# A change to a kernel

A Trainium2 kernel in raw Bass. Each change is traced through the code before it is run; then its result is given, and at the end why.

## The inputs

From the reference program:

~~~python
D_MODEL = 2048
BATCH = 1
SEQ = 256
DEPTH = 1
DEC_BATCH = 1
DEC_SEQ = 32
PAST_LEN = 128
CHUNK = 64
D_CONV = 1024
CONV_WIDTH = 31
N_HEADS = 16
N_KV_HEADS = 4
HEAD_DIM = 64
GROUP = N_HEADS // N_KV_HEADS
D_ATTN = N_HEADS * HEAD_DIM
KV_DIM = N_KV_HEADS * HEAD_DIM
D_MIX = D_CONV + D_ATTN
IN_COLS = 2 * D_CONV + D_ATTN + 2 * KV_DIM
ROT_DIM = HEAD_DIM // 4
ROPE_THETA = 500000.0
WINDOW = 128
WINDOW_CHUNKS = WINDOW // CHUNK
N_MEM = 256
MEM_HEADS = 4
MEM_HEAD_DIM = 128
D_MEM = MEM_HEADS * MEM_HEAD_DIM
PEER_HEADS = 8
N_KEYS = 128
N_EXPERTS = N_KEYS * N_KEYS
PEER_DK = 256
PEER_TOPK = 16
PEER_BLOCK = 256
EPS = 1e-6
NEG = -1e30
kernel_name = "hymba_conformer_swa_peer_stream_step"
~~~

The reference program's inputs, by name, type and shape:

~~~text
x_prompt: float32 [1, 256, 2048]
x_sample: float32 [1, 32, 2048]
mem_prompt: float32 [1, 256, 2048]
cache_conv: float32 [1, 1, 30, 1024]
cache_swa_k: float32 [1, 1, 128, 4, 64]
cache_swa_v: float32 [1, 1, 128, 4, 64]
cache_mem_k: float32 [1, 1, 256, 4, 128]
cache_mem_v: float32 [1, 1, 256, 4, 128]
norm_mix_g: float32 [1, 2048]
w_in: float32 [1, 2048, 3584]
conv_dw_w: float32 [1, 31, 1024]
conv_dw_b: float32 [1, 1024]
conv_ln_g: float32 [1, 1024]
conv_ln_b: float32 [1, 1024]
swa_sinks: float32 [1, 16]
w_out: float32 [1, 2048, 2048]
norm_cross_g: float32 [1, 2048]
norm_mem_g: float32 [1, 2048]
w_cq: float32 [1, 2048, 512]
w_ck: float32 [1, 2048, 512]
w_cv: float32 [1, 2048, 512]
w_co: float32 [1, 512, 2048]
norm_ffn_g: float32 [1, 2048]
peer_wq: float32 [1, 2048, 2048]
peer_subkeys: float32 [1, 8, 2, 128, 128]
peer_u: float32 [1, 16384, 2048]
peer_v: float32 [1, 16384, 2048]
norm_final_g: float32 [2048]
~~~

## The kernel

This version passes the check below. Parts that the changes do not touch are left out, as marked.

~~~python
from contextlib import ExitStack, contextmanager
import concourse.bass as bass
import numpy as np
from concourse import mybir
F32 = mybir.dt.float32
F32R = mybir.dt.float32r
U32 = mybir.dt.uint32
ALU = mybir.AluOpType
ACT = mybir.ActivationFunctionType
AX = mybir.AxisListType
ds = bass.ds
P = 128
D = 2048
DT = D // P
NP_, NS = 256, 32
N = NP_ + NS
MEM = 256
CONV = 1024
CT = CONV // P
# ... lines 20 to 24 left out
HD = 64
# ... lines 26 to 29 left out
K16 = 16
# ... lines 31 to 37 left out
RAW = 4
# ... lines 39 to 49 left out
XROW_IT, HST_IT, TURN_S = 29, 30, 1
XROW_EVAC, HST_EVAC = 4 * XROW_IT + TURN_S + 1, 4 * HST_IT + TURN_S + 1
NA = 32
NU = NP_ - NA
UNITS, HEADS = 18, 8
GROUP = P // NA
GROUPS = HEADS // GROUP
PICKS_A = GROUPS * K16
SAMPLE_UNIT, SAMPLE_PAIR = 16, 8
PAIR_ORDER = (0, 1, 4, 2, 5, 3, 6, 7, 8)
PICKS = 32
DC = D // 512
PQ_PARTS = {3: (0, 0), 4: (0, 1), 5: (1, 0), 6: (1, 1), 8: (2, 0), 9: (2, 1), 10: (3, 0), 11: (3, 1), 14: (8, 0)}
# ... lines 63 to 88 stand in the diff
BLK = 8
NBLK = 128 // BLK
C_ID, C_ONE, C_IOTA, C_ROT, C_COS, C_SIN, C_TOK = 0, 128, 256, 384, 512, 800, 1088
# ... lines 92 to 97 stand in the diff
    def done(self, ins, by=1):
        ins.then_inc(self.sem, by)
        self.n += by
    def wait(self, back=0):
        self.eng.wait_ge(self.sem, self.it + self.n - back)
    @contextmanager
    def loop(self, i, start, end, per):
# ... lines 105 to 108 left out
        self.n, self.it = n0 + per * (end - start), 0
# ... lines 110 to 124 left out
def cross_units():
    units = []
    for t in range(3):
        for hp in range(2):
            units.append(dict(t=t, hp=hp, rows=P if t < 2 else NS, subs=2, nk=MEM, pieces=[(0, P, 0), (P, P, 1)]))
    return units
def build(nc, dr):
    swa, cross = swa_units(), cross_units()
    ctx = ExitStack()
    with ctx:
        def sb(where, name, shape, dt=F32):
            return where.enter_context(nc.sbuf_tensor(name, shape, dt))
        def sem(name):
            return ctx.enter_context(nc.semaphore(name))
        cst = sb(ctx, "cst", [P, C_W])
        par = sb(ctx, "par", [P, Q_W])
        negsink = sb(ctx, "negsink", [P, 12])
        eps = sb(ctx, "eps", [P, 1])
        hT = sb(ctx, "hT", [P, DT, N])
        with ExitStack() as o:
# ... lines 145 to 152 stand in the diff
        with ExitStack() as o:
            memsq, memT = sb(o, "memsq", [P, DT, MEM]), sb(o, "memT", [P, DT, MEM])
        wh = sb(ctx, "wh", [P, RAW, DT, P], F32R)
        root = sb(ctx, "root", [P, N])
        rstd = sb(ctx, "rstd", [P, 2, N])
        with ExitStack() as o:
            xs = sb(o, "xs", [P, DT, NS])
        sqsum = sb(ctx, "sqsum", [P, N])
        sqt = sb(ctx, "sqt", [P, N])
        eidx = sb(ctx, "eidx", [P, PICKS], U32)
        gsp, hs, asp = sb(ctx, "gsp", [P, PICKS]), sb(ctx, "hs", [P, 2, PICKS]), sb(ctx, "asp", [P, PICKS])
        e = ExitStack()
        with e:
            mkvT = sb(e, "mkvT", [P, 8, MEM])
            mvtok = sb(e, "mvtok", [P, 2, MH * P])
            with ExitStack() as o:
# ... lines 169 to 186 left out
            with ExitStack() as o:
                sb(o, "over_B", [P, 2 * DT * N])
                with ExitStack() as o1:
                    xg = sb(o1, "xg", [P, DT, N])
                with ExitStack() as o1:
# ... lines 192 to 194 left out
                    with ExitStack() as o2:
# ... lines 196 to 198 left out
                    with ExitStack() as o2:
                        qcT = sb(o2, "qcT", [P, MH, N])
        u = ExitStack()
        with u:
# ... lines 203 to 208 stand in the diff
                sb(o, "over_operand_C", [P, 2304])
                skT = sb(o, "skT", [P, 16, NKEYS])
            with ExitStack() as o:
                ring_a0 = sb(o, "ring_a0", [P, D])
                xrow_a = sb(o, "xrow_a", [P, D])
            sb(u, "over_skT", [P, 4928])
            tv = sb(u, "tv", [P, UNITS, K16])
            gij = sb(u, "gij", [P, 3, UNITS, K16])
            den = sb(u, "den", [P, 2])
            cell, cellf = sb(u, "cell", [P, 2, HEADS, K16], U32), sb(u, "cellf", [P, 2, K16])
            expert, gsum = sb(u, "expert", [P, 2, HEADS, K16]), sb(u, "gsum", [P, 2, HEADS, K16])
            same = sb(u, "same", [P, 2, HEADS, K16])
            own_rows, packed = sb(u, "own_rows", [P, 2, HEADS, K16], U32), sb(u, "packed", [P, 2, GROUPS, K16], U32)
            hs_a = sb(u, "hs_a", [P, 2, PICKS_A])
            blk = sb(u, "blk", [P, 2, K16], U32)
            sb(u, "over_block", [P, 1296 - 3 * 256 - 256 - 2 * PICKS_A - 2 * PICKS_A])
            hbg = sb(u, "hbg", [P, 8, NU])
            sb(u, "over_ah", [P, 8 * NA])
            v12 = sb(u, "v12", [P, 2, K16])
            i12 = sb(u, "i12", [P, 2, K16], U32)
            i12f = sb(u, "i12f", [P, 2, K16])
            cand = sb(u, "cand", [P, K16, K16])
# ... lines 231 to 236 stand in the diff
            sb(u, "over_al0", [P, 960])
            hsum = sb(u, "hsum", [P, 2, 2, NU])
            with ExitStack() as o:
                ring_a1 = sb(o, "ring_a1", [P, D])
            with ExitStack() as o:
# ... lines 242 to 248 stand in the diff
            hin, hin_a = sb(v, "hin", [P, BLK, NU]), sb(v, "hin_a", [P, BLK, NA])
            gin = sb(v, "gin", [P, BLK, NP_])
            ah = sb(v, "ah", [P, 2, BLK, NP_], F32R)
            sb(v, "over_hbg", [P, 64])
            al = sb(v, "al", [P, 2, BLK, NP_], F32R)
        acc = ctx.enter_context(nc.psum_tensor("acc", [P, 4, 512], F32))
        mis = ctx.enter_context(nc.psum_tensor("mis", [P, 4, 512], F32))
# ... lines 256 to 258 left out
        sinks = par[:, Q_SINK:Q_SINK + 12]
        banks = [[tile[:, c, :] for c in range(DC)] for tile in (acc, mis)]
        spare = hT[:].rearrange("p a n -> p (a n)")
        part3, sres = spare[0:NS, 0:D], spare[0:NS, D:2 * D]
        ssq, sroot, srstd, stmp = sqt[:, 0:16], sqt[:, 16:20], sqt[:, 20:24], sqt[:, 24:28]
        def bcast(ap, n, axis):
            return ap.unsqueeze(axis).broadcast_to(list(ap.shape[:axis]) + [n] + list(ap.shape[axis:]))
# ... lines 266 to 273 left out
        split_hi, split_lo = sem("split_hi"), sem("split_lo")
# ... lines 275 to 285 left out
        def att_sems(tag):
            names = ("score", "negmax", "prob", "norm", "turned", "turnout", "value", "valhi", "vallo")
            return {n: sem(f"{tag}_{n}") for n in names}
# ... lines 289 to 292 left out
        eidx_ready, xs_ready, xrow_turned, xrow_out = sem("eidx_ready"), sem("xs_ready"), sem("xrow_turned"), sem("xrow_out")
        pick_in = [sem("pick_in0"), sem("pick_in1")]
        dot_done, sgelu_done, sact_ready, vsum_done = sem("dot_done"), sem("sgelu_done"), sem("sact_ready"), sem("vsum_done")
        hst_turned, hst_copied, hst_out, hst_in = sem("hst_turned"), sem("hst_copied"), sem("hst_out"), sem("hst_in")
        res_turned, part_in, part_sum = sem("res_turned"), sem("part_in"), sem("part_sum")
        routed, exp_done = sem("routed"), sem("exp_done")
# ... lines 299 to 305 stand in the diff
        hg_in, prod_done, ah_done, act_ready = sem("hg_in"), sem("prod_done"), sem("ah_done"), sem("act_ready")
        pv_done, fin_in = sem("pv_done"), sem("fin_in")
        fin_sq, fin_sum, fin_root, y_ready, ys_ready = sem("fin_sq"), sem("fin_sum"), sem("fin_root"), sem("y_ready"), sem("ys_ready")
# ... lines 309 to 314 left out
        def swa_scores(k, un):
            lo, t0, g = un["lo"], un["t0"], un["g"]
            rows = slice(lo, lo + HD)
            if un["kind"] == "prompt":
                k0, nk = un["keys"]
                return [(mis[:, k % 2, 256 * j:256 * j + nk],
                         qch[rows, un["q0"] // CHUNK, t0 + 2 * j:t0 + 2 * j + 2, :].rearrange("p t q -> p (t q)"),
# ... lines 322 to 329 left out
        def swa_result(un):
            rows, t = slice(un["lo"], un["lo"] + HD), 8 + un["t0"]
# ... lines 332 to 351 left out
        def _(sp):
            sp.dma_start(par[:], dr["par"]).then_inc(par_in, 16)
# ... lines 354 to 373 left out
            for b in range(NBLK):
# ... lines 375 to 378 left out
                sp.dma_start(dr["G"][b].rearrange("p j n -> p (j n)").rearrange("p (a c) -> p a c", a=4), bcast(zero[:], 4, 1)).then_inc(zero_out, 16)
            sp.dma_start(dr["ha"].rearrange("p j n -> p (j n)").rearrange("p (a c) -> p a c", a=8), bcast(zero[:], 8, 1)).then_inc(zero_out, 16)
# ... lines 381 to 392 left out
            for n in range(120, 128):
                sp.wait_ge(slot_used, U0 + n - RAW + 1)
                sp.dma_start(raw[:, n % 4], dr["u"][n]).then_inc(raw_in[n % 4], 16)
                if n == 121:
                    sp.wait_ge(h_out, 32)
                    sp.wait_ge(routed, 1)
                    sp.wait_ge(h_a_out, 16 * PICKS_A)
# ... lines 400 to 438 left out
        def _(act):
# ... lines 440 to 443 left out
            def split(dst, src, gain):
                act.activation(dst, src, ACT.Copy, scale=gain).then_inc(split_hi, 1)
            def one(ap):
                return ap.rearrange("p a n -> p (a n)")
# ... lines 448 to 462 left out
            def glu_iteration(i, first=False, last=False):
                for s in range(4):
                    if not (last and s >= 4 - AHEAD):
                        hi_next(GLU0, i, s)
                    if last:
                        for t in range(4 * s, 4 * s + 4):
                            act.activation(xg[:, t, :], hT[:, t, :], ACT.Copy, scale=par[:, Q_GMIX + t:Q_GMIX + t + 1]).then_inc(xg_ready, 1)
# ... lines 470 to 494 left out
            def attention(A, hooks):
                S, units, n = A["sems"], A["units"], len(A["units"])
                for k in range(n + 4):
# ... lines 498 to 509 left out
                    if 0 <= k - 4 < n:
                        act.wait_ge(S["value"], k - 3)
                        dh, _, src = A["result"](units[k - 4])
# ... lines 513 to 531 left out
            def ln_rootf():
                act.wait_ge(ln_var, 1)
                act.activation(root[:], acc[:, 1, 0:N], ACT.Sqrt, bias=eps[:, 0:1], scale=1.0 / CONV).then_inc(ln_root, 1)
            def conv_silu(t0, t1):
                act.wait_ge(ln_scaled, 1)
                for t in range(t0, t1):
                    act.activation(y[:, t, :], y[:, t, :], ACT.Silu, bias=par[:, Q_LB + t:Q_LB + t + 1],
                                   scale=par[:, Q_LG + t:Q_LG + t + 1]).then_inc(silu_done, 1)
            def conv_hi(t0, t1):
                for t in range(t0, t1):
                    act.wait_ge(silu_done, t + 1)
                    act.activation(xh[:, t, :], y[:, t, :], ACT.Copy).then_inc(split_hi, 1)
# ... lines 544 to 549 left out
            act.wait_ge(split_lo, DT + CT)
# ... lines 551 to 587 left out
            def normal_hi():
                for j in range(DT):
                    if j % 4 == 0:
                        act.wait_ge(xn_ready, j // 4 + 1)
                        if j < 12:
# ... lines 593 to 599 stand in the diff
                rows = slice(NS * (h % 4), NS * (h % 4) + NS)
                act.activation(stok[:, h:2 * HEADS:HEADS, s % 2, :], mis[:, s % 2, 0:2 * P].rearrange("p (t c) -> p t c", t=2), ACT.Copy)
                act.activation(stok[rows, SAMPLE_UNIT + h // 4, s % 2, :], mis[rows, s % 2, 2 * P:3 * P], ACT.Copy).then_inc(pq_out, 1)
            def softmax_exp(pair):
                act.wait_ge(top_ready, PAIR_ORDER.index(pair) + 1)
                act.activation(gij[:, 0, 2 * pair:2 * pair + 2, :], gij[:, 0, 2 * pair:2 * pair + 2, :], ACT.Exp).then_inc(exp_done, 1)
            def pack_rows(pair):
                act.wait_ge(own_ready, pair + 1)
                for h in (2 * pair, 2 * pair + 1):
                    q, a = h % GROUP, h // GROUP
                    act.dma_start(packed[NA * q:NA * q + NA, :, a, :], own_rows[P - NA:P, :, h, :]).then_inc(packed_in, 16)
# ... lines 611 to 628 left out
            def half_evac(q):
# ... lines 630 to 633 left out
                act.activation(hsum[:, q % 2], acc[:, c:c + 2, NU:2 * NU], ACT.Copy).then_inc(half_out, 1)
            act.sem_inc(gelu_done, 1)
            def row_evac(to, c, count):
                if c == 0:
                    act.wait_ge(xrow_turned, count)
                act.activation(to[:, 512 * c:512 * c + 512], mis[:, c, :], ACT.Copy).then_inc(xrow_out, 1)
            def hst_evac(s):
                if s == 0:
                    act.wait_ge(hst_turned, 1)
                act.activation(hst[0:NS, 512 * s:512 * s + 512], mis[0:NS, s, :], ACT.Copy).then_inc(hst_copied, 1)
            def four_times(count):
                act.wait_ge(xs_ready, count)
                act.activation(xs4[:], bcast(xs[:], P // NS, 2), ACT.Copy).then_inc(xs4_ready, 1)
            def gelu_a(c):
                at = slice(A_CHUNK * c, A_CHUNK * c + A_CHUNK)
                act.wait_ge(dot_a_done, A_CHUNK * c + A_CHUNK)
                act.activation(hs_a[:, 1, at], hs_a[:, 0, at], ACT.Gelu).then_inc(gelu_a_done, 1)
            def u_hook(n):
# ... lines 652 to 657 left out
                if n in PACK:
                    pack_rows(PACK[n])
                if n == 1:
                    four_times(1)
                if n == 4 * XROW_IT - 1:
# ... lines 663 to 673 stand in the diff
                    act_hi(0, 0)
            u_iteration(0, gelu=False, hook=u_hook)
            def act_hi(b, r):
# ... lines 677 to 701 left out
            def final_root(n, rows):
                act.activation(sroot[0:rows, n:n + 1], ssq[0:rows, 12 + n:13 + n], ACT.Sqrt, bias=eps[0:rows, 0:1],
                               scale=1.0 / D).then_inc(fin_root, 1)
# ... lines 705 to 715 left out
        def _(dve):
            own = Own(dve, dve_own)
            def lo_next(base, i, s, stride=4):
                n = s + AHEAD
                dve.wait_ge(hi_done, slot_no(base, i, s, stride) + AHEAD + 1)
                dve.tensor_tensor(wl[:, n % 4], raw[:, n % 4], wh[:, n % 4].bitcast(F32), ALU.subtract).then_inc(lo_done, 1)
            def slot_ready(base, i, s, stride=4):
                dve.wait_ge(slot_used, slot_no(base, i, s, stride) + 1)
            def split(dst, src, gain, hi, count):
                dve.wait_ge(split_hi, count)
                dve.scalar_tensor_tensor(dst, src, gain, hi.bitcast(F32), ALU.mult, ALU.subtract).then_inc(split_lo, 1)
            def one(ap):
                return ap.rearrange("p a n -> p (a n)")
            def norm_recip(n, src, cols=N):
# ... lines 730 to 732 left out
                own.wait(0)
                own.done(dve.tensor_scalar(t, src[:, 0:cols], 1.0 / D, EPS, ALU.mult, ALU.add))
                for _ in range(2):
                    own.wait(0)
                    own.done(dve.tensor_tensor(t, t, r, ALU.mult))
                own.wait(0)
                own.done(dve.tensor_scalar(t, t, -0.5, 1.5, ALU.mult, ALU.add))
                own.wait(0)
# ... lines 741 to 746 left out
            for t in range(DT):
                if t == 4:
                    dve.wait_ge(hi_done, 1)
                    dve.tensor_tensor(wl[:, 0], raw[:, 0], wh[:, 0].bitcast(F32), ALU.subtract).then_inc(lo_done, 1)
                split(xl[:, t, :], hT[:, t, :], par[:, Q_GMIX + t:Q_GMIX + t + 1], xh[:, t, :], t + 1)
            dve.wait_ge(hi_done, 2)
            dve.tensor_tensor(wl[:, 1], raw[:, 1], wh[:, 1].bitcast(F32), ALU.subtract).then_inc(lo_done, 1)
            def conv(ct, first, n0, n1):
                for n in range(n0, n1):
                    a = n % 2
                    if n == 31:
                        own.wait(0)
                        dve.tensor_tensor(one(y[:, ds(ct, 1), 0:NP_]), cacc[:, 0, 0:NP_], cacc[:, 1, 0:NP_], ALU.add)
                        dve.tensor_tensor(one(y[:, ds(ct, 1), NP_:N]), cacc[:, 0, S0:YW], cacc[:, 1, S0:YW], ALU.add).then_inc(conv_dve, 1)
# ... lines 761 to 763 left out
                    if n >= 2:
                        own.wait(1)
# ... lines 766 to 773 left out
            def glu_iteration(i, with_conv, first=False, last=False):
                for s in range(4):
# ... lines 776 to 780 left out
                    if s % 2 == 0:
                        if not (first and s == 0):
                            dve.wait_ge(sig_done, 2 * i + s // 2)
                        dve.tensor_tensor(gsb[:, 0, :], acc[:, s, 0:N], rstd[:, 1, :], ALU.mult).then_inc(gate_done, 1)
                        dve.wait_ge(gate_done, 2 * i + s // 2 + 1)
                        dve.sem_inc(acc_free, 1)
                    else:
# ... lines 788 to 790 left out
                        dve.tensor_tensor(one(glu[:, ds(ct, 1), HIST + S0:XW]), acc[:, s, NP_:N], gsb[:, 2, NP_:N], ALU.mult).then_inc(acc_free, 1)
# ... lines 792 to 822 left out
            def rope(n):
# ... lines 824 to 833 left out
                own.wait(0)
# ... lines 835 to 839 left out
            def attention(A, hooks):
                S, units, n = A["sems"], A["units"], len(A["units"])
                for k in range(n + 4):
# ... lines 843 to 848 left out
                    if k < n:
# ... lines 850 to 857 left out
                        own.wait(0)
                        if A is SWA:
                            c = un["sink"]
                            own.done(dve.scalar_tensor_tensor(small[:, r, 2:2 + m], small[:, r, 0:m], -A["scale"], negsink[:, c:c + m], ALU.mult, ALU.min))
                            own.wait(0)
                            dve.tensor_tensor(small[:, r, 4:4 + m], small[:, r, 2:2 + m], sinks[:, c:c + m], ALU.add).then_inc(S["negmax"], 1)
                        else:
                            dve.tensor_scalar(small[0:R, r, 2:2 + m], small[0:R, r, 0:m], -A["scale"], None, ALU.mult).then_inc(S["negmax"], 1)
                    if 0 <= k - 1 < n:
# ... lines 867 to 870 left out
                        if A is SWA:
                            own.done(dve.tensor_tensor(tot, tot, small[0:R, r, 8:8 + m], ALU.add))
                            own.wait(0)
                        own.done(dve.reciprocal(small[0:R, r, 10:10 + m], tot))
                        own.wait(0)
# ... lines 876 to 879 left out
            def ln_center():
                dve.wait_ge(ln_stat, 1)
                dve.tensor_scalar(sqt[:], acc[:, 0, 0:N], 1.0 / CONV, None, ALU.mult).then_inc(ln_mean, 1)
                dve.wait_ge(ln_mean, 1)
                dve.tensor_tensor(y[:], y[:], bcast(sqt[:], CT, 1), ALU.subtract).then_inc(ln_mean, 1)
            def ln_scale():
                dve.wait_ge(ln_root, 1)
                own.done(dve.reciprocal(sqsum[:], root[:]))
                own.wait(0)
                dve.wait_ge(ln_sq, 4)
                dve.tensor_tensor(y[:], y[:], bcast(sqsum[:], CT, 1), ALU.mult).then_inc(ln_scaled, 1)
            def conv_lo(t0, t1):
                for t in range(t0, t1):
                    dve.wait_ge(split_hi, DT + t + 1)
                    dve.tensor_tensor(xl[:, t, :], y[:, t, :], xh[:, t, :].bitcast(F32), ALU.subtract).then_inc(split_lo, 1)
# ... lines 895 to 905 left out
            def mem_evac(m):
                slot_ready(MEM0, 0, m)
                dve.tensor_tensor(mkvT[:, m, :], acc[:, 2 + m % 2, 0:MEM], rstd[:, 0, 0:MEM], ALU.mult).then_inc(acc_free, 1)
# ... lines 909 to 913 left out
            with dve.Fori(0, 4) as i:
                for s in range(4):
# ... lines 916 to 918 left out
                    dve.tensor_tensor(t, t, acc[:, s, 0:N], ALU.add).then_inc(acc_free, 1)
# ... lines 920 to 922 left out
            for s in range(4):
# ... lines 924 to 927 left out
                dve.tensor_tensor(qcT[:, s, :], acc[:, s, 0:N], rstd[:, 0, :], ALU.mult).then_inc(acc_free, 1)
            attention(CROSS, {})
            for s in range(4):
                lo_next(CO0, 0, s)
                for m in range(4 * s, 4 * s + 4):
# ... lines 933 to 936 left out
                    dve.tensor_tensor(hT[:, m, :], hT[:, m, :], acc[:, m % 4, 0:N], ALU.add).then_inc(co_free, 1)
                    dve.wait_ge(co_free, m + 1)
                    split(xl[:, m, :], hT[:, m, :], par[:, Q_GFFN + m:Q_GFFN + m + 1], xh[:, m, :], 2 * DT + CT + m + 1)
                dve.wait_ge(co_free, 4 * s + 4)
                dve.sem_inc(acc_free, 1)
            def pq(i, first):
                for s in range(4):
# ... lines 944 to 950 left out
                        dve.wait_ge(pq_score, 4 * i + s - 1)
                    dve.tensor_tensor(qp[:, s % 2, :], acc[:, s, 0:N], rstd[:, 1, :], ALU.mult).then_inc(acc_free, 1)
# ... lines 953 to 959 stand in the diff
                dve.nop(nofuse=True)
            def route(un, part):
# ... lines 962 to 998 left out
            def u_evac(q):
# ... lines 1000 to 1004 left out
                dve.tensor_tensor(hbg[:, c:c + 2, :], acc[:, c:c + 2, 0:NU], hsum[:, q % 2], ALU.add).then_inc(acc_free, 2)
            def softmax_top(pair):
                two = slice(2 * pair, 2 * pair + 2)
                own.wait(0)
                dve.tensor_tensor(gij[:, 0, two, :], tv[:, two, :], bcast(tv[:, two, 0], K16, 2), ALU.subtract).then_inc(top_ready, 1)
            def softmax_gates(pair):
                gates = gij[:, 0, 2 * pair:2 * pair + 2, :]
                dve.wait_ge(exp_done, PAIR_ORDER.index(pair) + 1)
                own.done(dve.tensor_reduce(den[:], gates, AX.X, ALU.add))
                own.wait(0)
                own.done(dve.reciprocal(den[:], den[:]))
                own.wait(0)
                own.done(dve.tensor_tensor(gates, gates, bcast(den[:], K16, 2), ALU.mult))
            def sample_picks():
                dve.scalar_tensor_tensor(eidx[:].rearrange("p (a r) -> p a r", a=2), gij[:, 1, SAMPLE_UNIT:UNITS, :], float(NKEYS),
                                         gij[:, 2, SAMPLE_UNIT:UNITS, :], ALU.mult, ALU.add).then_inc(eidx_ready, 1)
                own.wait(0)
                own.done(dve.tensor_copy(gsp[:].rearrange("p (a r) -> p a r", a=2), gij[:, 0, SAMPLE_UNIT:UNITS, :]))
            def head_cells(pair):
# ... lines 1024 to 1028 left out
                own.wait(1)
                own.done(dve.tensor_scalar(blk[:], blk[:], 3, None, ALU.logical_shift_right))
                own.wait(1)
                own.done(dve.scalar_tensor_tensor(cellf[:], j_, float(NP_), cellf[:], ALU.mult, ALU.add))
                own.wait(0)
                dve.scalar_tensor_tensor(cell[:, t, h:h + 2], blk[:], float((P - 1) * BLK * NP_), cellf[:], ALU.mult, ALU.add).then_inc(cells_ready, 1)
                if t == 1:
                    own.done(dve.tensor_copy(own_rows[:, 0, h:h + 2], expert[:, t, h:h + 2]))
                    own.wait(0)
                    dve.tensor_scalar(own_rows[:, 1, h:h + 2], expert[:, t, h:h + 2], float(NA), cst[:, C_TOK + 2:C_TOK + 3],
                                      ALU.mult, ALU.add).then_inc(own_ready, 1)
            def gate_sum(m):
                (t, h), r = SUM_UNITS[m // K16], m % K16
                if r == 0:
                    own.wait(0)
                if m >= 2:
                    dve.wait_ge(sums_ready, m - 1)
# ... lines 1046 to 1051 stand in the diff
                dve.wait_ge(xrow_turned, 1)
                own.done(dve.tensor_tensor(xs[:], hT[:, :, NP_:N], bcast(par[:, Q_GFFN:Q_GFFN + DT], NS, 2), ALU.mult))
                own.wait(0)
                dve.tensor_tensor(xs[:], xs[:], bcast(rstd[:, 1, NP_:N], DT, 1), ALU.mult).then_inc(xs_ready, 1)
# ... lines 1056 to 1063 stand in the diff
                    dve.wait_ge(xrow_out, 8)
                dve.wait_ge(pick_in[g % 2], 16 * (g // 2 + 1))
                dve.tensor_tensor_reduce(ring[:, g % 2, :], ring[:, g % 2, :], xrow[:], 1.0, 0.0, ALU.mult, ALU.add,
# ... lines 1067 to 1070 left out
                    sample_picks()
                else:
                    head_cells(pair)
# ... lines 1074 to 1082 stand in the diff
                    if part == 0:
                        dve.wait_ge(pq_out, 2 * (un % HEADS) + 2)
                    route(un, part)
# ... lines 1086 to 1089 left out
                sums(PQ_SUMS.get(m, 0))
            def u_extras(n):
# ... lines 1092 to 1095 left out
                if n in PARTS:
                    route(*PARTS[n])
                if n in TOP:
                    softmax_top(TOP[n])
                    if TOP[n] == SAMPLE_PAIR:
                        own.wait(0)
# ... lines 1102 to 1116 left out
            def product(b):
                dve.wait_ge(hg_in, 80 * (b + 1))
                dve.tensor_tensor(gin[:, :, 0:NU], hin[:], gin[:, :, 0:NU], ALU.mult)
                dve.tensor_tensor(gin[:, :, NU:NP_], hin_a[:], gin[:, :, NU:NP_], ALU.mult).then_inc(prod_done, 1)
# ... lines 1121 to 1125 left out
            def pick_add(g):
                dve.wait_ge(pick_in[g % 2], 16 * ((PICKS + g) // 2 + 1))
                if g == 0:
# ... lines 1129 to 1131 left out
                    dve.tensor_scalar(xrow[:], ring[:, 0, :], asp[:, 0:1], None, ALU.mult).then_inc(vsum_done, 1)
                    return
                dve.wait_ge(vsum_done, g)
                dve.scalar_tensor_tensor(xrow[:], ring[:, g % 2, :], asp[:, g:g + 1], xrow[:], ALU.mult, ALU.add).then_inc(vsum_done, 1)
            def sample_sum(n):
# ... lines 1137 to 1143 left out
                if n < 4:
                    other = (sres, ring[0:NS, 0, :], ring[0:NS, 1, :], part3)[n]
                    dve.tensor_tensor(xrow[0:NS, :], xrow[0:NS, :], other, ALU.add).then_inc(part_sum, 1)
# ... lines 1147 to 1149 left out
            def final_rstd(n, rows):
# ... lines 1151 to 1154 left out
                for _ in range(2):
                    own.wait(0)
                    own.done(dve.tensor_tensor(t, t, r, ALU.mult))
                own.wait(0)
                own.done(dve.tensor_scalar(t, t, -0.5, 1.5, ALU.mult, ALU.add))
                own.wait(0)
                own.done(dve.tensor_tensor(r, r, t, ALU.mult))
                own.wait(0)
# ... lines 1163 to 1191 left out
            dve.scalar_tensor_tensor(xrow[0:NS, :], xrow[0:NS, :], srstd[0:NS, 2:3], gfb[0:NS, :], ALU.mult, ALU.mult).then_inc(ys_ready, 1)
            for n, t in enumerate((1, 0)):
                dve.wait_ge(fin_sq, DC * n + DC)
                dve.tensor_reduce(ssq[:, 12 + t:13 + t], ssq[:, DC * t:DC * t + DC], AX.X, ALU.add).then_inc(fin_sum, 1)
# ... lines 1196 to 1201 left out
        def _(pe):
            def product(out, w, mh, ml, n, before=None, freed=None):
                wr, blocks = w
                for j in range(n):
# ... lines 1206 to 1209 left out
                    pe.matmul(out, wh[:, wr, b, :], ml(j), start=False, stop=False)
                    ins = pe.matmul(out, wl[:, wr, b, :], mh(j), start=False, stop=(j == n - 1))
# ... lines 1212 to 1214 left out
            def slot(base, i, s, mh, ml, cols=N, before=None, stride=4, freed=None):
# ... lines 1216 to 1218 left out
                product(acc[:, s % 4, 0:cols], (s % 4, lambda j: j), lambda j: mh[:, j, 0:cols], lambda j: ml[:, j, 0:cols],
                        DT, before, freed).then_inc(slot_used, 1)
            def u_slot(i, s, first=False):
                g = slot_no(U0, i, s)
                pe.wait_ge(lo_done, g + 1)
                pe.wait_ge(acc_free, g + 1)
# ... lines 1225 to 1232 stand in the diff
                    n = n0 + c
                    pe.wait_ge(sq_done, n + 1)
                    for j in range(2):
                        ins = pe.matmul(mis[:, bank, 0:cols], ones, sqb[:, n % 2, j, 0:cols], start=(c == 0 and j == 0), stop=(c == 7 and j == 1))
                    ins.then_inc(sq_used, 1)
            slot(GLU0, 0, 0, xh, xl, before=lambda j: pe.wait_ge(split_lo, j + 1))
            pe.wait_ge(const_in, 16)
            squares(0, 2, N)
            for s in range(1, 4):
                slot(GLU0, 0, s, xh, xl)
            with pe.Fori(1, 4) as i:
                for s in range(4):
                    slot(GLU0, i, s, xh, xl)
# ... lines 1246 to 1318 left out
            def ln_sum():
                pe.wait_ge(rstd_done, 2)
                pe.wait_ge(ln_added, 1)
                pe.matmul(acc[:, 0, 0:N], ones, sqsum[:], start=True, stop=True).then_inc(ln_stat, 1)
# ... lines 1323 to 1344 left out
            pe.wait_ge(split_lo, DT + CT)
# ... lines 1346 to 1351 left out
            pe.wait_ge(split_lo, 2 * DT + CT)
# ... lines 1353 to 1389 left out
            def scores(i, s, first):
# ... lines 1391 to 1397 left out
                rows = slice(NS * (h % 4), NS * (h % 4) + NS)
# ... lines 1399 to 1437 left out
            def v_iteration(i, first=False, last=False):
                for s in range(16):
# ... lines 1440 to 1445 left out
                    end = last and s == 15
# ... lines 1447 to 1457 left out
                    ins.then_inc(pv_done if end else slot_used, 1)
# ... lines 1459 to 1465 left out
        def _(pool):
            own = Own(pool, pool_own)
            def one(ap):
                return ap.rearrange("p a n -> p (a n)")
# ... lines 1470 to 1492 left out
            for t in range(1, CT - 1):
                pool.wait_ge(conv_dve, t + 1)
                if t > 1:
                    own.wait(0)
# ... lines 1497 to 1501 left out
            pool.wait_ge(conv_dve, CT)
            own.wait(0)
            pool.tensor_tensor(sqsum[:], sqsum[:], y[:, CT - 1, :], ALU.add).then_inc(ln_added, 1)
# ... lines 1505 to 1510 left out
            for c in range(1, 4):
                pool.wait_ge(ln_sq, c + 1)
                if c == 1:
                    own.done(pool.tensor_tensor(sqacc[:], sqb[:, 0], sqb[:, 1], ALU.add))
                    own.wait(0)
                    pool.sem_inc(ln_used, 2)
                else:
                    own.wait(0)
                    own.done(pool.tensor_tensor(sqacc[:], sqacc[:], sqb[:, c % 2], ALU.add))
            own.wait(0)
# ... lines 1521 to 1528 left out
            with pool.Fori(0, 4) as i, own.loop(i, 0, 4, 8):
                for s in range(4):
                    t = one(hT[:, ds(4 * i + s, 1), :])
                    pool.wait_ge(acc_free, slot_no(OUT0, i, s) + 5)
                    own.wait(0)
                    own.done(pool.tensor_tensor(sqt[:], t, t, ALU.mult))
                    own.wait(0)
                    own.done(pool.tensor_tensor(sqsum[:], sqsum[:], sqt[:], ALU.add))
            own.wait(0)
# ... lines 1538 to 1542 left out
            for m in range(DT):
                pool.wait_ge(co_free, m + 1)
                own.wait(0)
                own.done(pool.tensor_tensor(sqt[:], hT[:, m, :], hT[:, m, :], ALU.mult))
                own.wait(0)
                own.done(pool.tensor_tensor(sqsum[:], sqsum[:], sqt[:], ALU.add))
            own.wait(0)
# ... lines 1550 to 1552 left out
            for a in range(4):
                pool.tensor_tensor(xn[:, 4 * a:4 * a + 4, :], hT[:, 4 * a:4 * a + 4, 0:NP_], bcast(rstd[:, 1, 0:NP_], 4, 1), ALU.mult).then_inc(xn_ready, 1)
            def pick(g):
# ... lines 1556 to 1560 left out
                pool.indirect_dma_start(ring[:, g % 2, :], None, dr["ur" if g < PICKS else "vr"],
                                        bass.IndirectOffsetOnAxis(ap=eidx[:, k:k + 1], axis=0)).then_inc(pick_in[g % 2], 16)
            def own_pick(g):
                a, r = g // K16, g % K16
                if g == 0:
                    pool.wait_ge(pq_score, 16)
# ... lines 1567 to 1576 stand in the diff
                for g in range(A_CHUNK * c, A_CHUNK * c + A_CHUNK):
                    a, r = g // K16, g % K16
                    pool.indirect_dma_start(own_cells, bass.IndirectOffsetOnAxis(ap=packed[:, 1, a, r:r + 1], axis=0), hs_a[:, 1, g:g + 1],
                                            None).then_inc(h_a_out, 16)
            cells_of = dr["G"].rearrange("b p j n -> (b p j n)").unsqueeze(1)
            def write_cells(t, h):
                pair = 4 * (1 - t) + h // 2
                pool.wait_ge(cells_ready, PAIR_ORDER.index(pair) + 1)
# ... lines 1585 to 1592 stand in the diff
                            pool.wait_ge(sums_ready, K16 * SUM_UNITS.index((t, h)) + r + 4)
                        pool.indirect_dma_start(cells_of, to, gsum[:, t, h, r:r + 1], None).then_inc(scattered[t], 16)
                    else:
                        pool.indirect_dma_start(cells_of, to, gij[:, 0, 2 * pair + h % 2, r:r + 1], None).then_inc(scattered[t], 16)
            pool.wait_ge(zero_out, 16 * (NBLK + 1))
            for t, h in WRITES:
# ... lines 1599 to 1608 stand in the diff
            pool.wait_ge(routed, 1)
            pick(0)
# ... lines 1611 to 1618 left out
            for q, to in ((1, ring[0:NS, 0, :]), (2, ring[0:NS, 1, :]), (3, part3)):
                pool.dma_start(to, xrow[NS * q:NS * q + NS, :]).then_inc(part_in, 16)
            pool.wait_ge(ys_ready, 1)
            pool.dma_start(dr["ys"], xrow[0:NS, :]).then_inc(ys_out, 16)
# ... lines 1623 to 1652 left out
def kernel(x_prompt, x_sample, mem_prompt, cache_conv, cache_swa_k, cache_swa_v, cache_mem_k, cache_mem_v,
# ... lines 1654 to 1666 left out
    order = [HD * h + d for t in range(8) for h in (8 * (t // 4) + t % 4, 8 * (t // 4) + t % 4 + 4) for d in range(HD)]
# ... lines 1668 to 1675 left out
    par = np.concatenate(
# ... lines 1677 to 1696 left out
    dr = {n: nc.dram_tensor("in_" + n, x.shape, F32, kind="ExternalInput").ap() for n, x in host.items()}
    for n, shape in outs.items():
        dr[n] = nc.dram_tensor("out_" + n, shape, F32, kind="ExternalOutput").ap()
# ... lines 1700 to 1706 left out
    def rows(t):
# ... lines 1708 to 1716 left out
~~~

## The check

Each version is built for the chip and then run in the instruction-level simulator with its race detector on. The run must end, and the outputs must be finite and agree with the reference within bounds. A version can fail by a data race, a semaphore race, a deadlock, NaN or inf, wrong values, a read of memory that it has not written, or a refusal by the build. The simulator fills memory that was never written with NaN and refuses most reads of bytes that still belong to an earlier tile.

## Change 1, to the kernel above

~~~diff
--- before.py
+++ after.py
@@ -63,26 +63,27 @@
 PQ_TOP, PQ_EXP, PQ_GATES = {6: 0, 11: 1}, {7: 0, 12: 1}, {7: 0, 12: 1}
 PQ_PACK = {9: 0, 14: 1}
 PQ_SUMS = {12: 8, 13: 8}
-PARTS = {4: (8, 1), 8: (9, 0), 12: (9, 1), 16: (4, 0), 20: (4, 1), 24: (5, 0), 28: (5, 1), 31: (10, 0), 35: (10, 1), 38: (11, 0),
-         42: (11, 1), 45: (6, 0), 49: (6, 1), 52: (7, 0), 56: (7, 1), 60: (12, 0), 64: (12, 1), 68: (13, 0), 73: (13, 1),
-         77: (14, 0), 81: (14, 1), 85: (15, 0), 90: (15, 1), 95: (16, 0), 99: (16, 1), 103: (17, 0), 107: (17, 1)}
-TOP = {12: 4, 28: 2, 42: 5, 56: 3, 73: 6, 90: 7, 107: 8}
+PARTS = {4: (8, 1), 5: (9, 0), 7: (9, 1), 12: (4, 0), 15: (4, 1), 17: (5, 0), 20: (5, 1), 29: (10, 0), 32: (10, 1), 35: (11, 0),
+         37: (11, 1), 44: (6, 0), 47: (6, 1), 49: (7, 0), 52: (7, 1), 63: (12, 0), 65: (12, 1), 68: (13, 0), 71: (13, 1),
+         79: (14, 0), 81: (14, 1), 84: (15, 0), 87: (15, 1), 101: (16, 0), 105: (16, 1), 109: (17, 0), 113: (17, 1)}
+TOP = {7: 4, 20: 2, 37: 5, 52: 3, 71: 6, 87: 7, 113: 8}
 EXP = {n + 1: p for n, p in TOP.items()}
 GATES = {n + 2: p for n, p in TOP.items()}
-PACK = {32: 2, 60: 3}
+PACK = {24: 2, 56: 3}
 SUM_UNITS = ((1, 1), (1, 2), (1, 3), (0, 1), (1, 4), (1, 5), (0, 2), (0, 3), (1, 6), (1, 7), (0, 4), (0, 5), (0, 6), (0, 7))
-SUMS = {1: 6, 2: 6, 3: 4, 5: 6, 6: 5, 7: 5, 15: 5, 17: 5, 19: 6, 31: 4, 32: 4, 33: 4, 36: 4, 37: 4, 39: 4, 40: 4, 41: 4,
-        46: 4, 47: 4, 48: 4, 51: 4, 53: 4, 54: 4, 55: 4, 57: 4, 59: 5, 61: 5, 62: 6, 63: 5, 65: 5, 66: 6,
-        76: 4, 78: 4, 79: 4, 80: 4, 82: 4, 84: 4, 86: 4, 88: 4, 93: 8, 94: 8, 96: 8, 98: 8}
+SUMS = {0: 16, 1: 16, 11: 16, 23: 8, 24: 4, 25: 8, 27: 8, 28: 4, 41: 16, 43: 16, 55: 4, 56: 8, 57: 4, 59: 8, 60: 4, 61: 4,
+        73: 8, 74: 4, 75: 8, 76: 4, 77: 8, 89: 4, 91: 8, 93: 4, 95: 8, 97: 4, 99: 4}
+WIDE_SUMS = 3
 DOT_SLOTS = list(range(10, 71, 4)) + [78, 82, 86, 90] + list(range(92, 116, 2))
 A_DOTS = {n: g for g, n in enumerate(DOT_SLOTS)}
 A_GELUS = {24: 0, 40: 1, 56: 2, 72: 3, 92: 4, 100: 5, 108: 6, 116: 7}
 A_CHUNK = 4
 WRITES = ((1, 0), (1, 1), (1, 2), (1, 3), (0, 0), (0, 1), (1, 4), (1, 5), (0, 2), (0, 3), (1, 6), (1, 7), (0, 4), (0, 5), (0, 6), (0, 7))
-A_PICKS = {(1, 2): {2: 0, 4: 1}, (1, 3): {8: 2}, (0, 0): {8: 3}, (0, 1): {0: 4, 12: 5}, (1, 4): {0: 6, 4: 7}, (1, 5): {0: 8, 6: 9},
-           (0, 2): {0: 10, 6: 11}, (0, 3): {0: 12, 6: 13}, (1, 6): {0: 14, 6: 15}, (1, 7): {0: 16, 8: 17}, (0, 4): {2: 18, 10: 19},
-           (0, 5): {4: 20}, (0, 6): {0: 21, 4: 22, 9: 23, 13: 24}, (0, 7): {0: 25, 3: 26, 8: 27, 13: 28}}
-A_CELLS = {(0, 1): 0, (1, 5): 1, (0, 3): 2, (1, 7): 3, (0, 5): 4}
+A_PICKS = {(1, 2): {0: (0, 1)}, (1, 3): {14: (2,)}, (0, 0): {10: (3,)}, (0, 1): {6: (4,)}, (1, 4): {0: (5,), 11: (6,)},
+           (1, 5): {3: (7,), 15: (8,)}, (0, 2): {0: (9,), 5: (10,)}, (0, 3): {0: (11,), 9: (12,)}, (1, 6): {0: (13,), 11: (14,)},
+           (1, 7): {3: (15,), 15: (16,)}, (0, 4): {0: (17, 18)}, (0, 5): {0: (19,), 10: (20,)},
+           (0, 6): {0: (21,), 4: (22,), 9: (23,), 14: (24,)}, (0, 7): {0: (25,), 5: (26,), 11: (27,)}}
+A_CELLS = {(1, 4): 0, (0, 2): 1, (1, 6): 2, (0, 4): 3, (0, 6): 4, (0, 7): 5}
 V_DOTS = {2 * n: n for n in range(PICKS)}
 V_GELU = 2 * PICKS
 V_ADDS = {V_GELU + 1 + 13 * n // 8: n for n in range(PICKS)}
@@ -92,6 +93,10 @@
 C_W = 1091
 Q_GMIX, Q_GCROSS, Q_GMEM, Q_GFFN, Q_GFIN, Q_CW, Q_CB, Q_LG, Q_LB, Q_SINK = 0, 16, 32, 48, 64, 80, 328, 336, 344, 352
 Q_W = 364
+def own_ring(g):
+    return g % 2 if g < K16 else (g - K16) % 3
+def ring_users(g):
+    return [k for k in range(g + 1) if own_ring(k) == own_ring(g)]
 class Own:
     def __init__(self, eng, sem):
         self.eng, self.sem, self.n, self.it = eng, sem, 0, 0
@@ -145,8 +150,10 @@
             gfb = sb(o, "gfb", [P, D])
             sb(o, "over_xh", [P, DT * N - D])
             yout = sb(o, "yout", [P, 2, D])
-        xhl = sb(ctx, "xhl", [P, 2, DT, N], F32R)
-        xh, xl = xhl[:, 0], xhl[:, 1]
+        xhl = sb(ctx, "xhl", [P, DT, 2, N], F32R)
+        xh, xl = xhl[:, :, 0], xhl[:, :, 1]
+        xu = xhl[:].rearrange("p d a n -> p d (a n)")
+        xuh, xul = xu[:, :, 0:NU], xu[:, :, NU:2 * NU]
         with ExitStack() as o:
             raw = sb(o, "raw", [P, RAW, DT, P])
         wl = sb(ctx, "wl", [P, RAW, DT, P], F32R)
@@ -203,6 +210,8 @@
             with ExitStack() as o:
                 ring = sb(o, "ring", [P, 2, D])
                 xrow = sb(o, "xrow", [P, D])
+            with ExitStack() as o:
+                ring_a2 = sb(o, "ring_a2", [P, D])
             stok = sb(u, "stok", [P, UNITS, 2, NKEYS])
             with ExitStack() as o:
                 qp = sb(o, "qp", [P, 2, N])
@@ -231,6 +240,8 @@
             tsel = sb(u, "tsel", [P, K16], U32)
             tab = sb(u, "tab", [P, 2, K16], U32)
             eqb = sb(u, "eqb", [P, 2, K16, K16])
+            with ExitStack() as o:
+                seq = sb(o, "seq", [P, K16 * K16 * (WIDE_SUMS + 1)])
             sb(u, "over_sun", [P, 272])
             with ExitStack() as o:
                 xn = sb(o, "xn", [P, DT, NP_])
@@ -242,7 +253,7 @@
                 xs4 = sb(o, "xs4", [P, DT, P // NS, NS])
             with ExitStack() as o:
                 hst = sb(o, "hst", [P, D])
-        ring_a = (ring_a0, ring_a1)
+        ring_a = (ring_a0, ring_a1, ring_a2)
         v = ExitStack()
         with v:
             sb(v, "over_ring", [P, 3 * D])
@@ -299,7 +310,7 @@
         zeroed, zero_out, cells_ready = sem("zeroed"), sem("zero_out"), sem("cells_ready")
         xn_ready, xn_free, sums_ready = sem("xn_ready"), sem("xn_free"), sem("sums_ready")
         xs4_ready, own_ready, packed_in = sem("xs4_ready"), sem("own_ready"), sem("packed_in")
-        pick_a_in = [sem("pick_a_in0"), sem("pick_a_in1")]
+        pick_a_in = [sem("pick_a_in0"), sem("pick_a_in1"), sem("pick_a_in2")]
         dot_a_done, gelu_a_done, h_a_out = sem("dot_a_done"), sem("gelu_a_done"), sem("h_a_out")
         scattered = [sem("scattered0"), sem("scattered1")]
         half_out, gelu_done, h_out = sem("half_out"), sem("gelu_done"), sem("h_out")
@@ -593,7 +604,7 @@
                             act.wait_ge(xn_free, j // 4 + 1)
                         else:
                             act.wait_ge(slot_used, U0)
-                    split(xh[:, j, 0:NU], xn[:, j, 0:NU], par[:, Q_GFFN + j:Q_GFFN + j + 1])
+                    split(xuh[:, j, :], xn[:, j, 0:NU], par[:, Q_GFFN + j:Q_GFFN + j + 1])
             def pq_scores(i, s):
                 act.wait_ge(pq_score, 4 * i + s + 1)
                 h = 2 * i + s // 2
@@ -663,11 +674,12 @@
                     four_times(2)
                 if 3 <= n < 7:
                     row_evac(xrow_a, n - 3, 1)
-                if XROW_EVAC <= n < XROW_EVAC + 4:
-                    row_evac(xrow, n - XROW_EVAC, 2)
-                if HST_EVAC <= n < HST_EVAC + 4:
-                    hst_evac(n - HST_EVAC)
-                if n == HST_EVAC + 4:
+                for c in (0, 1):
+                    if XROW_EVAC <= n < XROW_EVAC + 2:
+                        row_evac(xrow, 2 * (n - XROW_EVAC) + c, 2)
+                    if HST_EVAC <= n < HST_EVAC + 2:
+                        hst_evac(2 * (n - HST_EVAC) + c)
+                if n == HST_EVAC + 2:
                     act.wait_ge(hst_copied, 4)
                     act.dma_start(dr["hst"], hst[0:NS, :]).then_inc(hst_out, 16)
                 if n == 4 * 31 + 2:
@@ -953,7 +965,7 @@
                     first_heads(4 * i + s)
             def normal_lo():
                 for j in range(DT):
-                    split(xl[:, j, 0:NU], xn[:, j, 0:NU], par[:, Q_GFFN + j:Q_GFFN + j + 1], xh[:, j, 0:NU], 3 * DT + CT + j + 1)
+                    split(xul[:, j, :], xn[:, j, 0:NU], par[:, Q_GFFN + j:Q_GFFN + j + 1], xuh[:, j, :], 3 * DT + CT + j + 1)
             iota16 = iota[:, 0:K16]
             def waited(back):
                 own.wait(back)
@@ -1046,6 +1058,21 @@
                 u = HEADS * (1 - t)
                 dve.scalar_tensor_tensor(same[:, m % 2, 0:h + 1, :], expert[:, t, 0:h + 1, :], expert[:, t, h, r:r + 1], gij[:, 0, u:u + h + 1, :],
                                          ALU.is_equal, ALU.mult, accum_out=gsum[:, t, h, r:r + 1]).then_inc(sums_ready, 1)
+            def wide_sum(m):
+                t, h = SUM_UNITS[m // K16]
+                u, width = HEADS * (1 - t), K16 * (h + 1)
+                eq = seq[:, 0:K16 * width].rearrange("p (r x) -> p r x", r=K16)
+                experts, gates = one(expert[:, t, 0:h + 1, :]), one(gij[:, 0, u:u + h + 1, :])
+                if m == K16:
+                    dve.wait_ge(split_lo, 4 * DT + CT)
+                    dve.wait_ge(xs_ready, 1)
+                own.wait(0)
+                dve.wait_ge(sums_ready, m)
+                own.done(dve.tensor_tensor(eq, bcast(experts, K16, 1), bcast(expert[:, t, h, :], width, 2), ALU.is_equal))
+                own.wait(0)
+                own.done(dve.tensor_tensor(eq, eq, bcast(gates, K16, 1), ALU.mult))
+                own.wait(0)
+                dve.tensor_reduce(gsum[:, t, h, :], eq, AX.X, ALU.add).then_inc(sums_ready, K16)
             def own_x():
                 dve.tensor_tensor(xs[:], xn[:, :, NU:NP_], bcast(par[:, Q_GFFN:Q_GFFN + DT], NA, 2), ALU.mult).then_inc(xs_ready, 1)
             def sample_rows():
@@ -1056,8 +1083,8 @@
             def own_dot(g):
                 if g == 0:
                     dve.wait_ge(xrow_out, 4)
-                dve.wait_ge(pick_a_in[g % 2], 16 * (g // 2 + 1))
-                rows = ring_a[g % 2]
+                dve.wait_ge(pick_a_in[own_ring(g)], 16 * len(ring_users(g)))
+                rows = ring_a[own_ring(g)]
                 dve.tensor_tensor_reduce(rows[:], rows[:], xrow_a[:], 1.0, 0.0, ALU.mult, ALU.add, hs_a[:, 0, g:g + 1]).then_inc(dot_a_done, 1)
             def pick_dot(g):
                 if g == 0:
@@ -1074,9 +1101,14 @@
             summed = 0
             def sums(count):
                 nonlocal summed
-                for _ in range(count):
-                    gate_sum(summed)
-                    summed += 1
+                end = summed + count
+                while summed < end:
+                    if summed >= K16 and SUM_UNITS[summed // K16][1] <= WIDE_SUMS:
+                        wide_sum(summed)
+                        summed += K16
+                    else:
+                        gate_sum(summed)
+                        summed += 1
             def first_heads(m):
                 if m in PQ_PARTS:
                     un, part = PQ_PARTS[m]
@@ -1225,8 +1257,8 @@
                 for j in range(DT):
                     if first:
                         pe.wait_ge(split_lo, 3 * DT + CT + j + 1)
-                    pe.matmul(acc[:, s, 0:2 * NU].rearrange("p (a n) -> p a n", a=2), wh[:, s, j, :], xhl[:, :, j, 0:NU], start=(j == 0), stop=False)
-                    ins = pe.matmul(acc[:, s, 0:NU], wl[:, s, j, :], xh[:, j, 0:NU], start=False, stop=(j == DT - 1))
+                    pe.matmul(acc[:, s, 0:2 * NU], wh[:, s, j, :], xu[:, j, 0:2 * NU], start=(j == 0), stop=False)
+                    ins = pe.matmul(acc[:, s, 0:NU], wl[:, s, j, :], xuh[:, j, :], start=False, stop=(j == DT - 1))
                 ins.then_inc(slot_used, 1)
             def squares(n0, bank, cols):
                 for c in range(8):
@@ -1567,10 +1599,11 @@
                     pool.wait_ge(xrow_turned, 1)
                 if r == 0:
                     pool.wait_ge(packed_in, 16 * GROUP * (a + 1))
-                if g >= 2:
-                    pool.wait_ge(dot_a_done, g - 1)
-                pool.indirect_dma_start(ring_a[g % 2][:], None, dr["ur"],
-                                        bass.IndirectOffsetOnAxis(ap=packed[:, 0, a, r:r + 1], axis=0)).then_inc(pick_a_in[g % 2], 16)
+                before = ring_users(g)[:-1]
+                if before:
+                    pool.wait_ge(dot_a_done, before[-1] + 1)
+                pool.indirect_dma_start(ring_a[own_ring(g)][:], None, dr["ur"],
+                                        bass.IndirectOffsetOnAxis(ap=packed[:, 0, a, r:r + 1], axis=0)).then_inc(pick_a_in[own_ring(g)], 16)
             own_cells = dr["ha"].rearrange("p j n -> (p j n)").unsqueeze(1)
             def own_hidden(c):
                 pool.wait_ge(gelu_a_done, c + 1)
@@ -1585,8 +1618,8 @@
                 if h:
                     pool.wait_ge(scattered[t], 16 * K16 * h)
                 for r in range(K16):
-                    if r in A_PICKS.get((t, h), {}):
-                        own_pick(A_PICKS[t, h][r])
+                    for g in A_PICKS.get((t, h), {}).get(r, ()):
+                        own_pick(g)
                     to = bass.IndirectOffsetOnAxis(ap=cell[:, t, h, r:r + 1], axis=0)
                     if (t, h) in SUM_UNITS:
                         if r % 4 == 0:
@@ -1599,10 +1632,10 @@
                 write_cells(t, h)
                 if (t, h) in A_CELLS:
                     own_hidden(A_CELLS[t, h])
+            own_pick(28)
             own_pick(29)
-            own_hidden(5)
+            own_hidden(6)
             own_pick(30)
-            own_hidden(6)
             own_pick(31)
             own_hidden(7)
             pool.wait_ge(eidx_ready, 1)
~~~

### Trace

1. Hunks in order.
   - Schedule tables: `PARTS`, `TOP` (hence `EXP`, `GATES`), `PACK`, `SUMS`, new `WIDE_SUMS = 3`, `A_PICKS` (values become tuples), `A_CELLS`.
   - `own_ring`, `ring_users`: ring choice for own picks, two rings below g=16, three after.
   - `xhl` becomes [P, DT, 2, N]; views `xu`, `xuh`, `xul`.
   - `ring_a2` over the start of `u`; `seq` (1024 floats) after `eqb`; `ring_a` has three members; third `pick_a_in` semaphore.
   - ACT: `normal_hi` writes `xuh`; row and hst evacuations go two per slot (`mis` banks).
   - DVE: `normal_lo` writes `xul`; new `wide_sum`; `own_dot` and `sums` follow.
   - PE: `u_slot` uses `xu` and `xuh`.
   - Pool: `own_pick` waits through `ring_users`; `write_cells` loops over tuples; new tail order.

2. Counts of `SUMS`. 0, 1, 11 give 48; 23–28 give 8+4+8+8+4 = 32; 41, 43 give 32; 55–61 give 32; 73–77 give 32; 89–99 give 32. Total 208, plus `PQ_SUMS` 16, makes 224 = 14 units of 16. Wide units (h ≤ 3, not the first) start at m = 16, 32, 48, 96, 112, at slots 0, 1, 11, 41, 43, each with count 16, so `summed` never overshoots `end`.

3. Are the gates and experts ready for each sum? Units 2, 3 are gated at PQ 12, before slot 0. Units 8, 9: parts to 7, gates 9, sum 11. Units 4, 5: gates 22, sum 23. Units 10, 11: gates 39, sum 41. Units 6, 7: gates 54, sum 55. Units 12, 13: gates 73, sums from 73. Units 14, 15: gates 89, sums from 89. The last two need gates ahead of sums within one `u_extras` call. Those lines (1102–1116) are left out. `first_heads` does end with `sums(PQ_SUMS.get(m, 0))`, but that does not prove `u_extras`. This stays an open item.

4. `wide_sum` shapes at m=16: (t,h) = (1,2), u=0, width=48. `experts` is [P,48], broadcast to [P,16,48]; `expert[:, t, h, :]` [P,16] is broadcast on axis 2 to the same shape. The product with gates reduced on X gives [P,16], the values the narrow form accumulates. Largest width is 64, so 16·64 = 1024, exactly `seq`. All operands are SBUF fp32 on VectorE, and the reduction is along the free dimension, which the Trainium skill's VectorE page allows.

5. Is the chain inside `wide_sum` ordered? The skill warns that DRAIN does not make a same-engine read-after-write safe. `own.done` / `own.wait(0)` stands between compare, multiply and reduce. `dve.wait_ge(sums_ready, m)` waits for the previous reduce before `seq` is reused. The reduce adds 16; at m=64 `gate_sum` waits 63, met only by reaching 64. Increments above 1 on a compute instruction already occur, `.then_inc(acc_free, 2)`. All `sums_ready` increments are DVE's, with the order kept.

6. What lies under `seq`? It starts where `over_sun` (272) starts, and `xn` starts 272 later; `over_al0` adds 960, so 1232 floats precede `hsum`, and 1024 fit. It overlays 752 floats of `xn`. Readers of `xn`: ACT `split`, DVE `normal_lo`, `own_x`. The m=16 wait `split_lo >= 4*DT + CT` = 72 is the last of `normal_lo`: its counts start after 3·16+8 = 56 and add 16. Each such split waited for ACT's `split_hi`. `xs_ready >= 1` covers `own_x`. The call site of `own_x` is left out; if it came after sums at slot 0 DVE would block itself, and nothing printed shows that it does. Last use of `seq` is slot 43.

7. The `xhl` layout. `xu[:, j]` is 576 floats; `xuh` is 0:224, `xul` 224:448, crossing from the old hi half into the lo half of the same j. Could that write hit data still being read by the last query slot? ACT waits `xn_free >= j//4+1` for j < 12 and `slot_used >= U0` after. Per tile j the product reads both halves of j, and no new address leaves tile j. The inc site of `xn_free` is left out, but both halves of a tile were already overwritten behind the same waits. `xul` follows `xuh` by the `split_hi` wait.

8. `u_slot`: moving operand 448 contiguous columns into `acc[:, s, 0:448]`, under 512 and one bank. Columns 0:224 are the hi product and 224:448 the lo product, as the former `(a n)` output was. The next matmul adds `wl`·`xuh` into 0:224. PE waits `split_lo` per j on the first pass. `u_evac` reads 0:NU and `half_evac` NU:2·NU, unchanged.

9. `ring_a2` lies on floats 0–2047 of `u`, that is `stok` units 0–7 (256 floats each). Does the first write come before unit 7 is routed? The first user is g=18, in (0,4) at r=0, after `cells_ready >= 7` (pair 6, slot 73). Route (7,1) runs at slot 52, and `top_ready`/`cells_ready` work of later pairs follows it through `own.wait(0)`. Closed by that wait.
   Afterwards `pick(0)` writes `ring[:, 0]` over the same bytes. Pool has by then passed `own_hidden(7)`, which waits `gelu_a_done >= 8`, and ACT's `gelu_a(7)` waits `dot_a_done >= 32`. Dot 30 has read it.

10. Ring waits. g=16 → ring 0 after user 14; 17 → ring 1 after 15; 18 → ring 2, none before; 19 → ring 0 after 16; 31 → ring 0 after 28. `pick_a_in` target is 16·len(users): g=17 on ring 1 has nine users, 144, correct. One transfer per ring is in flight at a time, because the next waits for the dot.

11. Deadlock test, pool position against dot slots.
    - g=2 (needs sums 48 at slot 1, dot 0 at 10) for dot slot 18.
    - g=5 (cells at 22, dot 3 at 22) for 30; g=8 (sums 96 at 28) for 42.
    - g=9 (cells at 39) for 46; g=13 (cells at 54) for 62; g=16 (sums 160 at 61, pack at 56) for 78.
    - g=18 (cells at 73) for 86; g=20 (sums 188 by 77, dot 17 at 82) for 92.
    - g=21 (cells at 89) for 94; g=22 (sums 196 at 89, dot 19 at 90) for 96; g=24 (sums 208 at 93, dot 21 at 94) for 100.
    - g=27 (sums 220 at 97, dot 24 at 100) for 106; g=30 (GELU 6 on ACT at 108) for 112; g=31 for 114.
    Each requirement precedes its dot. `A_CELLS`: chunk 0 after picks to 6, chunk 3 after 18, chunk 5 after 27; the required dots are already picked. GELU 5 sits at 100, after dot 23 at 98. No cycle.

12. Tail of routing. Last part at 113, `TOP` 113, exp at 114, gates 115. ACT's evacuation to `xrow` (over `stok` units 16, 17) starts at 118; ACT waited `top_ready >= 9` at 114, after route (17,1). Evacuation: 118 → banks 0, 1; 119 → 2, 3; hst 122, 123; DMA at 124 after `hst_copied >= 4`. `hst` overlays `ring_a1`; `gelu_a(7)` at 116 already waited for all 32 dots. `pack_rows(2)` at 24 follows gates 22, and pack 3 at 56 follows 54.

13. Weighing. Every printed dependency closes. Open are the order of gates and sums at slots 73 and 89, and the place of `own_x`. The riskiest new access is `ring_a2` over `stok`, closed by `cells_ready >= 7`. Forecast: it passes.

Verdict before the run: it passes the check (chance of passing: 80 in 100).

### Result

The version failed with a data race.

~~~text
RaceCondition: Single-core race (core 0)
WRITE(h_own) without proper synchronization with prior op WRITE(h_own) that updates h_a_out to 304, but this WRITE only waited on h_a_out >= 256. Both are SDMA packets (numbered per (queue, engine) ring, over the whole run, in the order their producers registered them): prior is packet #296 on SWDGE queue 0 (qPoolDynamic) engine 12; current is packet #318 on SWDGE queue 0 (qPoolDynamic) engine 4: different SDMA engines of one queue, and nothing but a waited semaphore orders packets across engines. Remedy: wait the earlier DMA's semaphore before issuing the later one, or keep every packet of on [cut]
Prior Instruction I-12658 :  PL DMACopy out=[dt.float32@h_own_set:[[1, 524288], [1, 1]]] in=[dt.float32@hs_a_set+50:[[64, 128], [1, 1]], dt.uint32@packed_set+50:[[64, 128], [1, 1]], R[Pool_last_index_12656]] queue=qPoolDynamic mode=Copy oob_is_err=True cce_op=AluOpType.bypass single_packet=False ant_dge_precooked=False  update:S[h_a_out]+=16
Current Instruction I-12734 :  PL DMACopy out=[dt.float32@h_own_set:[[1, 524288], [1, 1]]] in=[dt.float32@hs_a_set+53:[[64, 128], [1, 1]], dt.uint32@packed_set+53:[[64, 128], [1, 1]], R[Pool_last_index_12732]] queue=qPoolDynamic mode=Copy oob_is_err=True cce_op=AluOpType.bypass single_packet=False ant_dge_precooked=False  update:S[h_a_out]+=16
~~~

## Trying a fix

The message sets two Pool scatters into `h_own` against each other: the prior takes `hs_a` +50, so g=18 and `h_a_out` 304; the current takes +53, so g=21, knowing only 256. Its remedy text is cut. Two heads of one token can choose one expert, so both scatters can name one cell. `own_hidden` never waits on `h_a_out`; order came only from completions of DMAs issued in between. `A_CELLS` now puts chunk 4 after `(0, 6)` and chunk 5 after `(0, 7)`. Between them Pool waits for the scatters of `(0, 6)` and dots 22 to 24, whose DMAs all precede chunk 4. A repair can order every scatter behind the earlier ones. A wait before each scatter also covers pairs inside a chunk and chunks 5 and 6, and keeps the new tables.

~~~diff
--- before.py
+++ after.py
@@ -1610,4 +1610,5 @@
                 for g in range(A_CHUNK * c, A_CHUNK * c + A_CHUNK):
                     a, r = g // K16, g % K16
+                    pool.wait_ge(h_a_out, 16 * g)
                     pool.indirect_dma_start(own_cells, bass.IndirectOffsetOnAxis(ap=packed[:, 1, a, r:r + 1], axis=0), hs_a[:, 1, g:g + 1],
                                             None).then_inc(h_a_out, 16)
~~~

Scatters go out in order of g, each adding 16, so `16 * g` is exactly the full count of all earlier ones; g=21 waits for 336, above 304. The awaited DMAs are already issued and need nothing further from Pool, so no cycle arises, and the final total stays 512. The remaining risk is a second fault in the new schedule or in `ring_a2`, which this race stopped the run from reaching. Chance of passing: 84 in 100.

The patched version passed the check.

The run confirms that the race is gone and that the new tables and `ring_a2` pass; the patched version was not run on a chip. The patch cures the fault between scatters and gives up the overlap of the four scatters in a chunk. The case where four heads' indices repeat inside one scatter remains: no wait can order that. The passing run does not separately prove chunks 5 and 6. The race had not stopped the failing run before `ring_a2`, as the try says: Pool issues picks 18, 21, 24 and 27 into it before the scatter of g=21, so of its users only pick 30 still lay ahead.

## Why change 1 failed

By the DMA page of the Trainium skill, all 16 engines post the increment of a DMA issued from Pool, and each engine's increment lands only after that engine's earlier writes. A scatter is thus ordered if its own full count was waited for, or that of a DMA issued after it on Pool's queue; here neither was. Before the change, `write_cells(0, 7)` and `own_pick(29)` gave chunk 4 that cover.

On a chip both writers of a cell likely carry the same GELU value, so harm is unlikely (not run).

The trace in hindsight. No step asked who orders the writes to `ha`. Step 11 placed the chunks, "chunk 5 after 27", but tested only whether each wait could be met, never whether two chunks could write one cell. Comparing `A_CELLS` old and new would have shown it: chunk 4 used to follow (0,5), so (0,6)'s scatters were issued after it and waited for before (0,7). The pick for dot 27, which `own_pick(29)` waited for, also lay between chunks 4 and 5. The change removed both covers.

The passing order had its own gap: no printed wait between `own_hidden(5)` and `own_hidden(6)` covers chunk 5, so the test's picks likely did not collide there. The protection was partly data. In the patched version the wait on `h_a_out` stands before each scatter and does not depend on the picks.

Step 13, "Every printed dependency closes", is therefore false. Its two open items, gate order and `own_x`, are not what the failing run reported. The recounts in steps 2, 4, 10 and the slot positions in step 11 hold.

To carry over. When a schedule moves indirect DMA writes whose indices can repeat across DMAs, find for each earlier write the full semaphore count that is waited on before the next one, and check that the DMA carrying that count is the earlier write itself or, on Pool's queue, one issued after it.
